# A change to a kernel

A Trainium2 kernel in raw Bass. Each change is traced through the code before it is run; then its result is given, and at the end why.

## The inputs

From the reference program:

~~~python
D_MODEL = 1024
BATCH = 1
SEQ = 256
DEPTH = 1
CONV_A_WIDTH = 512
CONV_A_K = 3
DN_HEADS = 8
DN_DK = 128
DN_DV = 128
DN_CONV_K = 5
CHUNK = 64
DN_QK = DN_HEADS * DN_DK
DN_VW = DN_HEADS * DN_DV
N_BRANCH = 2
D_FF = 2816
N_MOD = 9
EPS = 1e-6
SPLIT_SIZES = (
    CONV_A_WIDTH,
    CONV_A_WIDTH,
    CONV_A_WIDTH,
    2 * DN_QK + DN_VW,
    DN_VW,
    4 * DN_HEADS,
    N_BRANCH * D_MODEL,
)
IN_COLS = sum(SPLIT_SIZES)
SPLIT_OFFSETS = tuple(int(v) for v in np.cumsum(SPLIT_SIZES)[:-1])
DEPTH_2 = 2
N_MIXERS = 2
N_ATTN_LAYERS = (DEPTH_2 + 1) // 2
N_MLSTM_LAYERS = DEPTH_2 // 2
DA_HEADS = 8
DA_HEAD_DIM = 64
DA_V_DIM = 2 * DA_HEAD_DIM
DA_PROJ = 3 * DA_HEADS * 2 * DA_HEAD_DIM
Q_BLOCK = 128
REL_BUCKETS = 32
REL_MAX_DIST = 128
ML_HEADS = 4
ML_V_DIM = D_MODEL // ML_HEADS
ML_QK_DIM = ML_V_DIM // 2
ML_CHUNK = 64
CONV_WIDTH = 4
ML_QK_WIDTH = 2 * ML_HEADS * ML_QK_DIM
ML_V_WIDTH = ML_HEADS * ML_V_DIM
D_FF_2 = 4 * D_MODEL
_drawn_inputs = setup_inputs
def setup_inputs(seed=0):
    out = dict(first_inputs(seed))
    for name, value in second_inputs(seed + 1).items():
        if name != "x":
            out[name + "_2"] = value
    return out
def setup_inputs(seed=0):
    import zlib
    import numpy as np
    out = dict(_drawn_inputs(seed))
    spreads = {}
    factors = {'norm_ffn1': 4.169,
     'dn_norm': 8.0,
     'norm_ffn2': 7.014,
     'attn_lambda_q1_2': 8.0,
     'mlstm_norm_2': 2.844,
     'mlstm_b_i_2': 64.0,
     'mlstm_conv_b_2': 33.446,
     'mlstm_head_norm_2': 3.848}
    for name, (base, spread) in spreads.items():
        noise = np.random.default_rng([zlib.crc32(name.encode()), seed]).standard_normal(out[name].shape)
        drawn = base * np.exp(spread * noise) if base else spread * noise
        out[name] = __import__('jax').numpy.asarray(drawn.astype(out[name].dtype))
    for name, factor in factors.items():
        out[name] = (out[name] * factor).astype(out[name].dtype)
    return out
~~~

## The kernel

This version passes the check below. Parts that the changes do not touch are left out, as marked.

~~~python
from contextlib import ExitStack
import concourse.bass as bass
import numpy as np
from concourse import mybir
F32 = mybir.dt.float32
F32R = mybir.dt.float32r
ALU = mybir.AluOpType
ACT = mybir.ActivationFunctionType
AX = mybir.AxisListType
P = 128
S = 256
D = 1024
# ... lines 13 to 19 left out
CH = 64
# ... lines 21 to 29 left out
HALVES = 4
NRM = dict(ffn1=0, mix=8, ffn2=16, final=24, attn=32, mlstm=40, mlp=48, final2=64)
# ... lines 32 to 37 left out
def constants():
    r = np.arange(P)
    half, loc = r // CH, r % CH
    same = (half[:, None] == half[None, :])
    fwd = same & (loc[:, None] <= loc[None, :])
    bwd = same & (loc[:, None] >= loc[None, :])
    low = (half == 0)
# ... lines 45 to 47 left out
    def compact(m):
        return np.stack([m[t, half[t] * CH + i] for t in range(P)])
# ... lines 50 to 78 left out
    after = np.where(k[None, :] >= q[:, None], 0.0, NEG)
# ... lines 80 to 101 left out
class Plan:
    def __init__(self):
        self.slab, self.slabs, self.loads, self.sums, self.key = {}, [], [], {}, []
        self.uses, self.due = [0, 0, 0, 0], []
        self.shared, self.seen = {}, {0: 0, 1: 0, 10: 0}
    def weight(self, key, w, k0, nk, col, wide=False):
        self.slab[key] = len(self.slabs)
# ... lines 109 to 111 left out
        self.loads += self.due
        self.due = []
    def group(self, *key):
        if key[0] in ("ada", "mod") and key[1] in APART:
            b = 5 if key[0] == "ada" else 6
            at = b - 4
        elif key[0] in PAIRED:
            b, at = (10, 13)[self.uses[3] % 2], 0
            if b == 10:
                self.share(key, {0: (self.uses[0] + 1) // 2, 1: self.uses[0] // 2})
            self.sums[key] = (b, self.uses[3] // 2)
            self.uses[3] += 1
            return
        else:
            b, at = self.uses[0] % 2, 0
            self.share(key, {10: (self.uses[3] + 1) // 2})
        self.sums[key] = (b, self.uses[at] if at else self.uses[0] // 2)
        self.uses[at] += 1
# ... lines 130 to 132 left out
    def ada(self, p, late=True, halves=(0, 1)):
        parts = [("ada", 2 * p + a) for a in halves]
        if late:
            self.due += parts
        else:
            self.loads += parts
        if p not in BY_VECTOR:
            self.group("ada", p)
    def bank(self, *key):
        return self.sums[key]
def make_plan(A):
    plan = Plan()
    w_in = A["w_in"][0]
    for p in (2, 3):
# ... lines 147 to 155 stand in the diff
            plan.group(name, j)
    def ffn(name, up, down):
        ups, downs, mods = ADA[name]
        for i in range(11):
            for t in range(2):
                plan.weight((name, i, t), up, 0, 8, i * SLAB + t * FF)
                plan.group(name, i, t)
            if i in ups:
                plan.ada(ups[i], halves=(0,))
            if i - 1 in ups:
                plan.ada(ups[i - 1], halves=(1,))
            if i - 2 in ups:
                plan.group("mod", ups[i - 2])
            if name == "f2" and i == 0:
                plan.group("mod", 16)
        for g in range(4):
            for q in range(3):
                plan.weight((name + "d", g, q), down, 8 * q, min(8, KF - 8 * q), g * SLAB)
            plan.group(name + "d", g)
            if g in downs:
                plan.ada(downs[g])
            if g in mods:
                plan.group("mod", mods[g])
        if 4 in mods:
            plan.group("mod", mods[4])
    def mlp(name, w1, w2):
        columns(name, w1, 16)
        for g in range(4):
            for q in range(4):
# ... lines 185 to 193 stand in the diff
            plan.group(kind, key)
        elif kind == "ada":
            plan.ada(key)
        elif kind == "mod":
            plan.group("mod", key)
        elif kind == "row":
            pass
        elif kind == "ya":
            plan.weight((kind, key), A["w_a_out"][0], 0, 4, key * 2 * SLAB, True)
            plan.group("ya", key, 0)
            plan.group("ya", key, 1)
        else:
            first = {"b": 0, "c": 512, "v": 1024, "z": 4608, "ga": 5664, "gb": 6688}[kind]
            plan.weight((kind, key), w_in, 0, 8, first + key * SLAB)
            plan.group(kind, key)
    columns("wb", A["w_b_out"][0], 4)
    columns("wo", A["w_out"][0], 4)
    plan.ada(16)
    ffn("f2", A["w_ffn2_up"][0], A["w_ffn2_down"][0])
    for j in AQKV:
        plan.weight(("aqkv", j), A["attn_w_in_2"][0], 0, 8, j * SLAB)
        plan.group("aqkv", j)
    for part in range(2):
        for j in range(2):
            plan.weight(("ao", part, j), A["attn_w_out_2"][0], 4 * part, 4, 2 * j * SLAB, True)
            plan.group("ao", part, j, 0)
            plan.group("ao", part, j, 1)
    mlp("m0", A["mlp_w1_2"][0], A["mlp_w2_2"][0])
    for kind, j in MSLABS:
        plan.weight((kind, j), A["mlstm_w_in_2"][0], 0, 8, (j if kind == "mqk" else 4 + j) * SLAB)
        plan.group(kind, j)
    columns("mo", A["mlstm_w_out_2"][0], 4)
    mlp("m1", A["mlp_w1_2"][1], A["mlp_w2_2"][1])
    return plan
ADA = {"f1": ({0: 4, 2: 5, 4: 6, 6: 7, 8: 8}, {0: 9, 1: 10, 2: 11, 3: 12}, {1: 9, 2: 10, 3: 11, 4: 12}),
       "f2": ({1: 17}, {}, {})}
BY_VECTOR = (4, 5, 6, 7, 8, 17)
BY_TENSOR = (2, 3, 0, 1, 9, 10, 11, 12, 13, 14, 15, 16)
MSLABS = ([("mqk", 0), ("mqk", 2), ("mvo", 0), ("mqk", 1), ("mvo", 1), ("mqk", 3)]
          + [("mvo", j) for j in range(2, 8)])
MSILU = (0, 2, 1, 3)
MT = (7, 2, 4, 3)
AQKV = [0, 4, 1, 5, 8, 9, 2, 6, 3, 7, 10, 11]
PAIRED = ("f1", "f1d", "f2", "f2d", "m0", "m1")
APART = (4, 5, 6, 7, 8, 9, 10, 11, 12, 13, 16, 17)
def turn(p):
    return (p + 2) % 4 if p < 4 else p
def with_ada(items, pairs):
    out = []
    for i, item in enumerate(items):
        out += [("mod", p) for j, p in pairs.items() if i == j + 3]
        out.append(item)
        out += [("row", p) for j, p in pairs.items() if i == j + 1]
        out += [("ada", p) for j, p in pairs.items() if i == j]
    return out
FIRST = [("qkv", (0, 0)), ("z", 0), ("qkv", (0, 1)), ("z", 1)] + [("qkv", (0, j)) for j in range(2, 6)]
FILL = with_ada([("c", 0), ("c", 1)] + [("qkv", (1, j)) for j in range(6)]
                + [("v", 0), ("v", 1), ("z", 2), ("z", 3)]
# ... lines 252 to 258 stand in the diff
HEADSTART = 15
def build(nc, A, out):
    ctx = ExitStack()
    KB = 1024
    reserved = 16 * KB
    end = 224 * KB - reserved
    plan = make_plan(A)
    def at(name, shape, dt, offset):
        size = 4 * int(np.prod(shape[1:]))
        assert offset + size <= end, (name, offset, size)
        return nc.alloc_sbuf_tensor_at(name, shape, dt, offset=reserved + int(offset)).ap()
    with ctx:
# ... lines 271 to 400 left out
        def s(name):
            if name not in SEM:
                SEM[name] = ctx.enter_context(nc.semaphore(name))
            return SEM[name]
# ... lines 405 to 411 left out
        LAST = len(plan.slabs) - 1
# ... lines 413 to 429 left out
        def arrived(e, what):
            i = load_of[what]
            e.wait_ge(raw_loaded[i % SLOTS], 16 * (i // SLOTS) + 16)
            return i % SLOTS
        def raw_half(n, h):
            w, k0, nk, col, wide = plan.slabs[n]
            r = load_of[("weight", n)] % SLOTS
            if wide:
                return raw4[r][:, :, h * SLAB:(h + 1) * SLAB], 4
# ... lines 439 to 452 stand in the diff
            return 5 if h in (5, 7) else 7
        def mod_at(i):
            return modc[:, i * KD:(i + 1) * KD]
        def gain_at(name):
            if name == "attn":
                return gcol[:, 2 * KD:3 * KD]
            o = {"mlp0": NRM["mlp"], "mlp1": NRM["mlp"] + 8}.get(name) or NRM[name]
            return prm[:, o:o + KD]
        NORMS = ["ffn1", "mix", "ffn2", "attn", "mlp0", "mlstm", "mlp1", "final2"]
        SPLIT = NORMS[:-1]
        LATE = NORMS[3:]
        MID = {"f1": 0, "f2": 11, "m0": 22, "m1": 38}
        @block.sync
        def _(sp):
            def load(i):
                kind, n = plan.loads[i]
                r = i % SLOTS
                if i >= SLOTS:
                    before, m = plan.loads[i - SLOTS]
                    if before == "ada":
                        p, a = divmod(m, 2)
                        if p in BY_VECTOR:
                            sp.wait_ge(s("row_sums"), 2 * BY_VECTOR.index(p) + a + 1)
                        else:
                            sp.wait_ge(s("ada_sums"), 2 * BY_TENSOR.index(p) + a + 1)
# ... lines 478 to 481 left out
                if kind == "ada":
# ... lines 483 to 524 left out
        def _(pool):
            pool.memset(cpad, 0.0).then_inc(s("cpad_zero"), 1)
            for n in range(LAST + 1):
                for h in ((0, 1) if by_pool(n) else (1,)):
                    src, k = raw_half(n, h)
                    half = (2 * n + h) % HALVES
                    pool.wait_ge(hi_ready, 2 * n + h + 1)
                    for kt in range(k):
                        pool.tensor_tensor(w_lo[half][:, kt, :], src[:, kt, :], w_hi[half][:, kt, :].bitcast(F32),
                                           ALU.subtract).then_inc(low_ready(n, h)[0], 1)
        @block.tensor
        def _(pe):
            def open_bank(*key):
                b, before = plan.bank(*key)
                if before:
                    pe.wait_ge(bank_free[b], before)
                for other, n in plan.shared.get(key, ()):
                    pe.wait_ge(bank_free[other], n)
                return b
            def ada_sums(p, halves=(0, 1)):
                b = open_bank("ada", p) if 0 in halves else plan.bank("ada", p)[0]
                for a in halves:
                    r = arrived(pe, ("ada", 2 * p + a))
                    for k in range(4):
                        mm = pe.matmul(bank(b)[32 * k:32 * k + 32, :], cpad[:, 4 * a + k, :], raw4[r][:, k, :],
                                       start=(a == 0), stop=(a == 1), skip_group_check=True)
                    mm.then_inc(s("ada_sums"), 1)
            def mod_sums(p):
                if p in BY_VECTOR:
                    pe.wait_ge(s("row_sums"), 2 * BY_VECTOR.index(p) + 2)
                else:
                    b, before = plan.bank("ada", p)
                    pe.wait_ge(bank_free[b], before + 1)
                b = open_bank("mod", p)
                for q in range(4):
                    mm = pe.matmul(bank(b)[:, q:q + 1], row_at(p)[:, q * P:(q + 1) * P], cs("ones")[:, 0:1],
                                   start=True, stop=True, skip_group_check=True)
                mm.then_inc(s("mod_sums"), 1)
            def half(n, h, b, hl, first, last, ready=None):
                w, k0, nk, col, wide = plan.slabs[n]
                i = (2 * n + h) % HALVES
                sem, count = low_ready(n, h)
                ks = range(0, 4) if wide else kparts(nk)[h]
                if h == 0:
                    pe.wait_ge(sem, count)
                by_tile = ready and ready[2] == 1
                for m, kt in [(m, kt) for kt in ks for m in range(2)] if by_tile else [(m, kt) for m in range(2) for kt in ks]:
                    if m == 0 and h:
                        pe.wait_ge(sem, count - (ks.stop - 1 - kt))
                    if m == 0 and ready and kt % ready[2] == 0:
                        pe.wait_ge(ready[0], ready[1] + (k0 + kt) // ready[2] + 1)
                    x, y = (w[i][:, kt - ks.start, m * P:(m + 1) * P] for w in (w_hi, w_lo))
                    z = hl(k0 + kt)
                    if b >= 10:
                        o = bank(b - 10 + m)
                        pe.matmul(two(b - 10 + m), x, z, start=(first and kt == ks.start), stop=False,
                                  skip_group_check=True)
                        mm = pe.matmul(o[:, 0:S], y, z[:, 0, :], start=False, stop=(last and kt == ks.stop - 1),
                                       skip_group_check=True)
                        continue
                    for q, (a, c) in enumerate(((x, 0), (x, 1), (y, 0))):
                        mm = pe.matmul(bank(b)[:, m * S:(m + 1) * S], a, z[c] if type(z) is tuple else z[:, c, :],
                                       start=(first and m == 0 and kt == ks.start and q == 0),
                                       stop=(last and kt == ks.stop - 1 and q == 2), skip_group_check=True)
                mm.then_inc(halves_done, 1)
            U, MIDS = (lambda k: u_hl[:, k]), (lambda k: mid_hl[:, :, k])
            MH = lambda k: (m_hl[0][:, k, :], m_hl[1][:, k, :])
            def slab(key, group, hl, q=0, nq=1, ready=None):
                n = plan.slab[key]
                b = open_bank(*group) if q == 0 else plan.bank(*group)[0]
                half(n, 0, b, hl, q == 0, False, ready)
# ... lines 596 to 601 stand in the diff
            def squares(norm, tiles=(0, 1, 6, 7)):
                v = NORMS.index(norm)
                if 0 in tiles:
                    pe.wait_ge(s("sum_ready"), v + 1)
                for k in (0, 1) if norm in LATE[:-1] else tiles:
                    if k == 6:
                        pe.wait_ge(s("sq_ready"), 4 * v + 4)
                    last = k == (1 if norm in LATE[:-1] else 7)
                    if norm == "final2":
                        for t in range(2):
                            mm = pe.matmul(bank(2)[:, t:t + 1], uf[:, k, t * P:(t + 1) * P], cs("ones")[:, 0:1],
                                           start=(k == 0 and t == 0), stop=last, skip_group_check=True)
                        continue
                    mm = pe.matmul(bank(2)[:, 0:S], cs("ones"), uf[:, k, :], start=(k == 0), stop=last,
                                   skip_group_check=True)
                    if norm == "attn":
                        mm = pe.matmul(bank(2)[:, S:2 * S], cs("ones"), sq2[0][:, k, :], start=False, stop=last,
                                       skip_group_check=True)
                if 6 in tiles:
                    mm.then_inc(s("ss_ready"), 1)
            def ffn(name, norm, then):
                ups, downs, mods = ADA[name]
# ... lines 624 to 630 stand in the diff
                        mod_sums(16)
                for g in range(4):
                    for q in range(3):
                        slab((name + "d", g, q), (name + "d", g), MIDS, q, 3, (s("mid_ready"), MID[name], 2))
                    if g in mods:
# ... lines 636 to 645 stand in the diff
                for j in range(n):
                    slab((name, j), (name, j), hl, ready=ready if j == 0 else None)
                    if due and j == 0:
                        squares(due)
                if pair:
                    squares(then, (0, 1))
                    ada_sums(pair, (0,))
                    squares(then, (6, 7))
                    ada_sums(pair, (1,))
            def turned_out(c):
# ... lines 656 to 662 left out
            def mlp(name, norm, then):
                columns(name, 16, U, u_ready(norm), due=norm)
# ... lines 665 to 668 left out
                        turned_out(g - 1)
            pe.wait_ge(s("c_ready"), 1)
            ada_sums(2)
            pe.wait_ge(s("consts_in"), 16)
            pe.wait_ge(s("x_in"), 16)
            for k in range(KD):
                for t in range(2):
                    mm = pe.transpose(bank(3 + k // 2)[:, (k % 2) * S + t * P:(k % 2) * S + (t + 1) * P],
                                      x_tm[:, t, k * P:(k + 1) * P], cs("ident"))
# ... lines 678 to 696 stand in the diff
                    if kind == "ada":
                        ada_sums(key)
                    elif kind == "mod":
                        mod_sums(key)
                    elif kind == "row":
                        pass
                    elif kind == "ya":
                        for h in range(2):
                            b = open_bank("ya", key, h)
                            pe.wait_ge(s("ya_ready"), 2)
                            half(plan.slab[(kind, key)], h, b, lambda k: ya_hl[:, k], True, True)
                            yield
                    else:
                        b = open_bank(kind, key)
                        first = u_ready("mix") if (kind, key) == FIRST[0] else None
                        for h in range(2):
                            half(plan.slab[(kind, key)], h, b, U, h == 0, h == 1, first)
                            yield
            def mixer():
                pieces = fill_pieces(FIRST + FILL)
# ... lines 717 to 725 stand in the diff
                    if i == 9:
                        mod_sums(13)
                for b, key in ((5, ("ada", 13)), (6, ("mod", 13))):
                    pe.wait_ge(bank_free[b], plan.bank(*key)[1] + 1)
                for hh in range(2):
                    def fill(place):
                        for _ in range(FILLS[hh].get(place, 0)):
                            next(pieces)
                    delta(hh, fill)
# ... lines 735 to 737 left out
                columns("wb", 4, U, (s("yb_ready"), 0, 4))
                columns("wo", 4, (lambda k: mg_hl[:, k]), (s("mg_ready"), 0, 2), then="ffn2", pair=16)
# ... lines 740 to 762 left out
            def delta(hh, fill):
# ... lines 764 to 795 left out
                def over(rows, n):
                    return rows if n < 2 else SIDES[1 - SIDES.index(rows)]
# ... lines 798 to 883 left out
            def attention():
# ... lines 885 to 984 left out
                for i, j in enumerate(AQKV):
                    b = open_bank("aqkv", j)
                    for h in range(2):
                        half(plan.slab[("aqkv", j)], h, b, U, h == 0, h == 1, u_ready("attn") if i == 0 else None)
                        after(2 * i + h)
                    if i == 0:
                        squares("attn")
                for part in range(2):
                    for c in range(4):
                        b = open_bank("ao", part, c // 2, c % 2)
                        half(plan.slab[("ao", part, c // 2)], c % 2, b, lambda k: a_hl[k // 4][:, k % 4], True, True,
# ... lines 996 to 998 left out
            def mlstm():
# ... lines 1000 to 1067 left out
                def after(t):
                    if t == 1:
                        squares("mlstm")
# ... lines 1071 to 1098 left out
                        product(3)
                    elif t == 20:
                        turned(1)
                    elif t == 22:
                        turned(2)
                    elif t == 23:
                        turned(3)
                for i, key in enumerate(MSLABS):
                    b = open_bank(*key)
                    for h in range(2):
# ... lines 1109 to 1118 stand in the diff
            attention()
            mlp("m0", "mlp0", "mlstm")
            mlstm()
            mlp("m1", "mlp1", "final2")
            squares("final2")
            turned_out(3)
        @block.scalar
        def _(act):
            chain = Chain(act, s("act_order"))
            link = chain.link
            def split_hi(n, h):
                if n > LAST:
                    return
                t = 2 * n + h
                if h == 0:
                    arrived(act, ("weight", n))
                if t >= HALVES:
                    act.wait_ge(halves_done, t - HALVES + 1)
                src, k = raw_half(n, h)
                act.copy(w_hi[t % HALVES][:, 0:k, :], src).then_inc(hi_ready, 1)
            def ahead(n):
                split_hi(n + 1, 0)
                split_hi(n + 1, 1)
# ... lines 1142 to 1149 left out
            def row_out(p):
                b, before = plan.bank("ada", p)
                act.wait_ge(s("ada_sums"), 2 * BY_TENSOR.index(p) + 2)
                if turn(p) >= 2:
                    act.wait_ge(s("mod_sums"), turn(p) - 1)
                act.copy(row_at(p), bank(b)).then_inc(bank_free[b], 1)
            def table(f):
                act.activation(act_mark, cc[:, 1:2], f)
            def norm(name):
                v = NORMS.index(name)
                act.wait_ge(s("ss_ready"), v + 1)
                act.activation(rms, bank(2)[:, 0:S], ACT.Sqrt, scale=1.0 / D, bias=cc[:, 0:1]).then_inc(s("rms_ready"), 1)
                if name in LATE:
# ... lines 1163 to 1175 stand in the diff
                    act.wait_ge(s("uf_ready"), first + k + 1)
                    act.activation(u_hi[:, k, :], uf[:, k, :], ACT.Identity, bias=mod_at(shift)[:, k:k + 1])\
                        .then_inc(s("u_hi_ready"), 1)
            def fresh(name, key, c):
                b, before = plan.bank(*key)
                act.wait_ge(bank_free[b], before + 1)
                g = gain_at(name)
                for k in (2 * c, 2 * c + 1):
                    op = act.activation((hg if name == "final2" else u_hi)[:, k, :], hT[:, k, :], ACT.Copy, scale=g[:, k:k + 1])
# ... lines 1185 to 1194 left out
            def ffn(name, norm_name, then):
                ups, downs, mods = ADA[name]
                if name == "f1":
# ... lines 1198 to 1204 left out
                for i in range(11):
                    a, b = (name, i, 0), (name, i, 1)
                    if a != ("f2", 0, 0):
# ... lines 1208 to 1213 left out
                    act.wait_ge(bank_free[ba], before_a + 1)
                    act.activation(sil, mt2, ACT.Silu).then_inc(s("sil_ready"), 1)
                    low_out(b)
                mid(10)
                table(ACT.Sqrt)
                for g in range(4):
                    for q in range(3):
                        ahead(plan.slab[(name + "d", g, q)])
                        if q == 0 and g - 1 in downs:
# ... lines 1223 to 1233 stand in the diff
                b, _ = plan.bank(*key)
                filled(key)
                op = act.copy(dst, two(b)) if f is None else act.activation(dst, two(b), f)
                op.then_inc(bank_free[b], 1)
            act.dma_start(cact, A["c"].rearrange("a (k p) -> p (a k)", p=P)).then_inc(s("c_in"), 16)
            act.dma_start(x_tm, A["x"][0].rearrange("(t p) d -> p t d", p=P)).then_inc(s("x_in"), 16)
            rows = []
            for n, a in (("ffn1", A["norm_ffn1"][0]), ("mix", A["norm_mix"][0]), ("ffn2", A["norm_ffn2"][0]),
                         ("final", A["norm_final"]), ("attn", A["attn_norm_2"][0]), ("mlstm", A["mlstm_norm_2"][0]),
# ... lines 1243 to 1257 left out
            act.wait_ge(s("cpad_zero"), 1)
            act.activation(cpad[:, :, 0:1], cact[:, :, None], ACT.Silu).then_inc(s("c_ready"), 1)
            for j, r, n, a in rows[4:]:
                act.dma_start(prow[r:r + n, j, :], a).then_inc(s("params_in"), 16)
            act.dma_start(onehot, A["consts2"][:, 0:384]).then_inc(s("bias_in"), 16)
            act.dma_start(relt[0:BUCKETS, :], A["rel_bias_2"]).then_inc(s("bias_in"), 16)
            act.wait_ge(s("cc_set"), 1)
            table(ACT.Sqrt)
            row_out(2)
# ... lines 1267 to 1277 stand in the diff
                act.wait_ge(s("conv_done"), n + 1)
                t = 8 * (j // 2) + HG * hh + 2 * (j % 2)
                for p in range(2):
                    x = cacc[n % 2].rearrange("q k (c t) -> q k c t", c=4)[:, :, p:4 - p:3 - 2 * p, :]
                    y = qkv[:, t:t + 2, p * P:(p + 1) * P]
                    op = act.activation(y.rearrange("q k (c t) -> q k c t", c=2), x, ACT.Silu)
                op.then_inc(s("silu_done"), 1)
            def take(kind, key, after):
                if kind == "qkv":
# ... lines 1287 to 1316 left out
            def fill_pieces(items):
                before, after = None, None
                for kind, key in items:
                    if kind in ("ada", "row", "mod"):
                        if kind == "row":
                            row_out(key)
                        continue
                    n = plan.slab[(kind, key)]
                    if (kind, key) != FIRST[0]:
                        split_hi(n + 1, 0)
# ... lines 1327 to 1330 left out
                    if (kind, key) != FIRST[0]:
                        split_hi(n + 1, 1)
# ... lines 1333 to 1339 left out
            def mixer():
                norm("mix")
                act.wait_ge(s("pads_zero"), 1)
                act.wait_ge(s("abc_in"), 64)
                pieces = fill_pieces(FIRST + FILL)
                for i in range(HEADSTART):
                    next(pieces)
                    if i == 0:
                        act.wait_ge(s("u_ready"), 8 * SPLIT.index("mix") + 8)
                        for k in range(KD):
                            op = act.activation(uf[:, k, :], uf[:, k, :], ACT.Identity, bias=mod_at(3)[:, k:k + 1])
# ... lines 1351 to 1356 stand in the diff
                                       bank(3)[:, 0:64].rearrange("p (a b) -> p a b", a=2)[:, :, 0:16], ACT.Sigmoid)\
                            .then_inc(s("beta_ready"), 1)
                        act.activation(tk(TE, 16), abc[:, 0:2, :].rearrange("p a b -> p (a b)"), ACT.Exp)\
                            .then_inc(s("a_exps"), 1)
                        act.wait_ge(s("sp_abs"), 1)
                        link(act.activation(tk(TAB), tk(TAB), ACT.Exp, scale=-1.0))
                        act.activation(tk(TAB), tk(TAB), ACT.Ln, bias=cc[:, 2:3]).then_inc(s("sp_ln"), 1)
                    if i == 7:
                        act.wait_ge(s("g_ps"), 1)
# ... lines 1366 to 1390 left out
                ahead(plan.slab[("f2", 0, 0)])
# ... lines 1392 to 1471 left out
            def attention():
# ... lines 1473 to 1568 left out
                for c in range(4):
                    if c in (1, 2):
                        split_hi(first + 16, c - 1)
# ... lines 1572 to 1660 left out
            ffn("f1", "ffn1", "mix")
            mixer()
            ffn("f2", "ffn2", "attn")
# ... lines 1664 to 1675 left out
        def _(dve):
# ... lines 1677 to 1682 left out
            def ahead(n):
                if n >= LAST or by_pool(n + 1):
                    return
                src, k = raw_half(n + 1, 0)
                half = (2 * n + 2) % HALVES
                dve.wait_ge(hi_ready, 2 * n + 3)
                dve.tensor_tensor(w_lo[half][:, 0:k, :], src, w_hi[half][:, 0:k, :].bitcast(F32), sub)\
                    .then_inc(low_ready(n + 1, 0)[0], 1)
            def filled(key):
                dve.wait_ge(halves_done, 2 * plan.slab[key] + 2)
            def mod_out(p):
                b, before = plan.bank("mod", p)
                dve.wait_ge(s("mod_sums"), turn(p) + 1)
                dve.tensor_tensor(modc[:, 4 * p:4 * p + 4], bank(b)[:, 0:4], prm[:, B_ADA + 4 * p:B_ADA + 4 * p + 4], add)\
                    .then_inc(bank_free[b], 1)
                dve.wait_ge(bank_free[b], before + 1)
            def rows(p, a):
                done = 2 * BY_VECTOR.index(p) + a
                r = arrived(dve, ("ada", 2 * p + a))
                if a == 0:
                    dve.wait_ge(s("mod_sums"), turn(p) - 1)
# ... lines 1704 to 1718 left out
            def summed(name, c):
                if c == 0 or c == 3 and name not in LATE[:-1]:
                    return
                dve.wait_ge(s("sq_ready"), 4 * NORMS.index(name) + c + 1)
# ... lines 1723 to 1725 left out
                if c == (3 if name in LATE[:-1] else 2):
# ... lines 1727 to 1729 left out
            MODS = {"ffn1": 0, "mix": 3, "ffn2": 6}
# ... lines 1731 to 1736 left out
            def root(name):
                dve.wait_ge(s("rms_ready"), [n for n in NORMS if not n.startswith("mlp")].index(name) + 1)
                link(dve.reciprocal(rstd, rms))
            def low(name, c):
                dve.wait_ge(s("u_hi_ready"), 8 * SPLIT.index(name) + 2 * c + 2)
                g = gain_at(name)
                for k in (2 * c, 2 * c + 1):
                    op = dve.scalar_tensor_tensor(u_lo[:, k, :], hT[:, k, :], g[:, k:k + 1], u_hi[:, k, :].bitcast(F32), mul, sub)
                op.then_inc(s("u_ready"), 2)
            def scaled(g, k):
                dve.scalar_tensor_tensor(uf[:, k, :], hT[:, k, :], g[:, k:k + 1], rstd, mul, mul).then_inc(s("uf_ready"), 1)
            def shifted_low(name, k):
                dve.wait_ge(s("u_hi_ready"), 8 * SPLIT.index(name) + k + 1)
                dve.scalar_tensor_tensor(u_lo[:, k, :], uf[:, k, :], mod_at(MODS[name])[:, k:k + 1],
# ... lines 1751 to 1757 stand in the diff
                    if k:
                        shifted_low(name, k - 1)
                shifted_low(name, KD - 1)
            def before_ups(key):
                b, n = plan.bank(*key)
                return sum(1 for k, v in plan.sums.items() if v[0] == b and v[1] < n and not k[0].endswith("d"))
            def total(key, dst):
                b, before = plan.bank(*key)
                dve.wait_ge(s(f"low_out{b}"), before_ups(key) + 1)
# ... lines 1767 to 1770 left out
            def residual(key, c, then, gate=None, factor=None):
# ... lines 1772 to 1786 left out
                            x = two(b - 10 + m)[:, part, :]
                            op = dve.scalar_tensor_tensor(hT[:, k, :], x, gate[:, k:k + 1], hT[:, k, :], mul, add)
                        if part == 0:
                            link(op)
                op.then_inc(bank_free[b], 1)
                dve.wait_ge(bank_free[b], before + 1)
                if then not in LATE or then == "final2":
                    square(c)
            def ffn(name, norm_name, gate, then):
# ... lines 1796 to 1801 stand in the diff
                def mid_low(i):
                    dve.wait_ge(s("mid_hi_ready"), MID[name] + i + 1)
                    sl = slice(2 * i, 2 * i + 2)
                    dve.tensor_tensor(mid_lo[:, sl, :], mt, mid_hi[:, sl, :].bitcast(F32), sub)\
                        .then_inc(s("mid_ready"), 1)
                for i in range(11):
                    a, b = (name, i, 0), (name, i, 1)
                    row = rows(ups[i - 1], 1) if i - 1 in ups else rows(ups[i], 0) if i in ups else iter(())
                    if a != ("f2", 0, 0):
# ... lines 1811 to 1819 left out
                    dve.wait_ge(s("sil_ready"), {"f1": 0, "f2": 11}[name] + i + 1)
                    dve.tensor_tensor(mt, sil, sil2, mul).then_inc(s("mid_f"), 1)
                    next(row, None)
                    if i - 2 in ups:
                        mod_out(ups[i - 2])
                    if name == "f2" and i == 1:
                        mod_out(16)
                mid_low(10)
                link(dve.tensor_scalar(gcol[:, KD:2 * KD], mod_at(gate), 0.5, None, mul))
                for g in range(4):
                    for q in range(3):
                        ahead(plan.slab[(name + "d", g, q)])
                        if q == 1 and g - 1 in mods:
                            mod_out(mods[g - 1])
                        if q == 1 and g and then in LATE:
# ... lines 1835 to 1839 left out
                if then in LATE:
                    low(then, 3)
                if 3 in mods:
                    mod_out(mods[3])
# ... lines 1844 to 1849 left out
            for c in (1, 2):
                summed("ffn1", c)
            dve.wait_ge(s("prm_T"), 1)
            dve.tensor_copy(prm[:, 0:ROWS1], bank(7)[:, 0:ROWS1])
            dve.tensor_copy(prm[:, P:P + ROWS2], bank(7)[:, P:P + ROWS2])
            link(dve.tensor_copy(prm[:, 2 * P:2 * P + ROWS3], bank(7)[:, 2 * P:2 * P + ROWS3]))
            dve.tensor_tensor(gain_at("attn"), prm[:, NRM["final"]:NRM["final"] + KD], prm[:, NRM["attn"]:NRM["attn"] + KD], mul)
            mod_out(2)
            mod_out(3)
            g = gains("ffn1")
            root("ffn1")
# ... lines 1861 to 1867 stand in the diff
                if low is not None:
                    ya_low(low)
                if kind == "ya":
                    ya_out(key, 1)
                    return None
                b, before = plan.bank(kind, key)
                if kind == "qkv":
                    hh, j = key
                    n = 6 * hh + j
# ... lines 1877 to 1923 left out
            def fill_pieces(items):
                before, low, due, rest = None, None, None, None
                for kind, key in items:
                    if kind in ("ada", "row", "mod"):
                        if kind == "mod":
                            due = key
                        continue
                    if (kind, key) != FIRST[0]:
# ... lines 1932 to 1948 left out
                    if due is not None:
                        mod_out(due)
                        due = None
# ... lines 1952 to 1960 left out
            def mixer():
                dve.wait_ge(s("consts_rest"), 16)
                norm("mix")
                mod_out(12)
# ... lines 1965 to 1968 left out
                pieces = fill_pieces(FIRST + FILL)
                for i in range(HEADSTART):
# ... lines 1971 to 1980 left out
                    if i == 12:
                        mod_out(13)
# ... lines 1983 to 2005 left out
                for j in range(4):
                    ahead(plan.slab[("wo", j)])
                    if j > 1:
                        summed("ffn2", j - 1)
                    filled(("wo", j))
                    residual(("wo", j), j, "ffn2", mod_at(5))
# ... lines 2012 to 2186 left out
            def mlp(name, norm_name, then):
# ... lines 2188 to 2192 left out
                for j in range(16):
# ... lines 2194 to 2201 left out
                    if j == 1:
                        dve.wait_ge(s("ss_ready"), NORMS.index(norm_name) + 1)
# ... lines 2204 to 2360 left out
            def mlstm():
                IG, X, T, LF, AR, CM, NCM, EM, ONE = range(9)
                row = lambda k: rows2[0:4, k, :]
                def take(i):
                    kind, j = MSLABS[i]
                    if kind == "mqk":
                        evict((kind, j), pad2[MSILU.index(j) % 2][:, :, 3:3 + S], rstd)
# ... lines 2368 to 2402 left out
                    dve.tensor_tensor(x[:, 0:S], rowp, cs2("after"), add)
                    dve.tensor_tensor(x[:, S:S + P], rowp[:, P:S], cs2("after")[:, 0:P], add).then_inc(s("m_d"), 1)
# ... lines 2405 to 2504 left out
            ffn("f1", "ffn1", 2, "mix")
            mixer()
            ffn("f2", "ffn2", 8, "attn")
# ... lines 2508 to 2537 left out
~~~

## The check

Each version is built for the chip and then run in the instruction-level simulator with its race detector on. The run must end, and the outputs must be finite and agree with the reference within bounds. A version can fail by a data race, a semaphore race, a deadlock, NaN or inf, wrong values, a read of memory that it has not written, or a refusal by the build. The simulator fills memory that was never written with NaN and refuses most reads of bytes that still belong to an earlier tile.

## Change 1, to the kernel above

~~~diff
--- before.py
+++ after.py
@@ -147,9 +147,11 @@
         plan.ada(p, False)
     for p in (2, 3):
         plan.group("mod", p)
-    for p in (0, 1):
-        plan.ada(p, False)
-        plan.group("mod", p)
+    plan.ada(0, False)
+    plan.group("mod", 0)
+    plan.ada(1, False, halves=(0,))
+    plan.due = [("ada", 3)]
+    plan.group("mod", 1)
     def columns(name, w, n, col=0):
         for j in range(n):
             plan.weight((name, j), w, 0, 8, col + j * SLAB)
@@ -185,9 +187,10 @@
                 plan.weight((name + "d", g, q), w2, 8 * q, 8, g * SLAB)
             plan.group(name + "d", g)
     ffn("f1", A["w_ffn1_up"][0], A["w_ffn1_down"][0])
-    plan.ada(13)
-    plan.group("mod", 13)
     for kind, key in FIRST + FILL:
+        if (kind, key) == FIRST[1]:
+            plan.ada(13)
+            plan.group("mod", 13)
         if kind == "qkv":
             hh, j = key
             plan.weight((kind, key), w_in, 0, 8, 1536 + 1024 * (j // 2) + 512 * hh + SLAB * (j % 2))
@@ -252,7 +255,7 @@
                 + [(k, j) for k in ("gb", "b") for j in range(2)] + [("gb", 2), ("gb", 3)]
                 + [("ga", j) for j in range(4)] + [("ya", 0), ("ya", 1)], {13: 14, 16: 15})
 TAPS = (("gb", 0), ("gb", 1))
-BY_POOL = ()
+BY_POOL = (FIRST[1],)
 EACH = {**{f"{x}{i}": 1 for x in "pl" for i in range(5)}, **{f"s{n}{x}": 1 for x in "ab" for n in range(1, 4)},
         "a1": 1, "a1b": 1, "a2": 1, "a5": 1, "e0": 1}
 FILLS = ({**EACH, **{f"s{n}c": 1 for n in range(3)}, "e": 2}, {**EACH, "e": 1})
@@ -439,14 +442,14 @@
             ks = kparts(nk)[h]
             return raw[r][:, ks.start:ks.stop, :], len(ks)
         def by_pool(n):
-            return n <= LAST and plan.key[n][0] in BY_POOL
+            return n <= LAST and plan.key[n] in BY_POOL
         by_vector = [n for n in range(len(plan.slabs)) if not by_pool(n)]
         by_gpsimd = [n for n in range(len(plan.slabs)) if by_pool(n)]
         def low_ready(n, h):
             if h:
                 return s("lo_ready1"), sum(raw_half(m, 1)[1] for m in range(n + 1))
             if by_pool(n):
-                return s("lo_ready_pool"), by_gpsimd.index(n) + 1
+                return s("lo_ready_pool"), 4 * by_gpsimd.index(n) + 4
             return s("lo_ready0"), by_vector.index(n) + 1
         OUT_BANKS = ((5, 7), (4, 6))
         def product_bank(h):
@@ -596,6 +599,13 @@
                 half(n, 1, b, hl, False, q == nq - 1, ready)
             def u_ready(norm):
                 return s("u_ready"), 8 * SPLIT.index(norm), 1
+            def first_slab(ready):
+                n = plan.slab[("f1", 0, 0)]
+                b = open_bank("f1", 0, 0)
+                half(n, 0, b, U, True, False, ready)
+                ada_sums(1, (1,))
+                mod_sums(1)
+                half(n, 1, b, U, False, True, ready)
             def warm(n):
                 for _ in range(n):
                     pe.matmul(bank(7), cs("ident"), cst[:, 0:512], start=True, stop=True, skip_group_check=True)
@@ -624,7 +634,10 @@
                 ready = u_ready(norm)
                 for i in range(11):
                     for t in range(2):
-                        slab((name, i, t), (name, i, t), U, ready=ready if i == 0 else None)
+                        if (name, i, t) == ("f1", 0, 0):
+                            first_slab(ready)
+                        else:
+                            slab((name, i, t), (name, i, t), U, ready=ready if i == 0 else None)
                     if i - 2 in ups:
                         mod_sums(ups[i - 2])
                     if name == "f2" and i == 0:
@@ -636,10 +649,11 @@
                         mod_sums(mods[g])
                     if g == 3 and then not in LATE:
                         squares(then, (0, 1))
-                    if g in downs:
+                        ada_sums(downs[g], (0,))
+                        squares(then, (6, 7))
+                        ada_sums(downs[g], (1,))
+                    elif g in downs:
                         ada_sums(downs[g])
-                if then not in LATE:
-                    squares(then, (6, 7))
                 if 4 in mods:
                     mod_sums(mods[4])
             def columns(name, n, hl, ready=None, then=None, due=None, pair=None):
@@ -678,19 +692,19 @@
                 if k % 2:
                     mm.then_inc(s("x_T"), 1)
             ada_sums(3)
-            squares("ffn1")
             pe.wait_ge(s("params_in"), 16 * NPAR)
             for j, rows in enumerate((ROWS1, ROWS2, ROWS3)):
                 mm = pe.transpose(bank(7)[:, j * P:j * P + rows], prow[0:rows, j, :], cs("ident")[0:rows, 0:rows])
             mm.then_inc(s("prm_T"), 1)
             mod_sums(2)
+            squares("ffn1")
             mod_sums(3)
+            ada_sums(0)
             pe.wait_ge(s("bias_in"), 32)
             pe.matmul(bank(6)[0:8, 0:384], relt[0:BUCKETS, :], onehot[0:BUCKETS, :], start=True, stop=True)\
                 .then_inc(s("brow_ps"), 1)
-            for p in range(2):
-                ada_sums(p)
-                mod_sums(p)
+            mod_sums(0)
+            ada_sums(1, (0,))
             follow = Follow(pe, s)
             def fill_pieces(items):
                 for kind, key in items:
@@ -717,9 +731,11 @@
                 pe.wait_ge(s("consts_rest"), 16)
                 for i in range(HEADSTART):
                     next(pieces)
+                    if i == 1:
+                        ada_sums(13)
                     if i == 3:
                         gates()
-                    if i == 5:
+                    if i == 6:
                         spread(0)
                     if i == 7:
                         gate_sums()
@@ -1109,10 +1125,8 @@
                         half(plan.slab[key], h, b, U, h == 0, h == 1, u_ready("mlstm") if i == 0 else None)
                         after(2 * i + h)
                 columns("mo", 4, lambda k: MH(k), (s("m_ready"), 0, 2), then="mlp1")
-            warm(4)
             ffn("f1", "ffn1", "mix")
-            ada_sums(13)
-            warm(2)
+            warm(1)
             mixer()
             warm(3)
             ffn("f2", "ffn2", "attn")
@@ -1163,13 +1177,19 @@
                     return
                 if name == "ffn2":
                     row_out(16)
+                if name == "mix":
+                    row_out(12)
+                    split_hi(plan.slab[FIRST[1]], 0)
                 shifted(name)
                 if name == "mix":
-                    row_out(13)
+                    split_hi(plan.slab[FIRST[1]], 1)
             def shifted(name):
                 first = 8 * SPLIT.index(name)
                 shift = {"ffn1": 0, "mix": 3, "ffn2": 6}[name]
                 for k in range(KD):
+                    if name == "ffn1" and k == 4:
+                        row_out(1)
+                        split_hi(0, 1)
                     if name == "ffn1" and k % 4 == 0:
                         b, before = plan.bank("mod", k // 4)
                         act.wait_ge(bank_free[b], before + 1)
@@ -1223,11 +1243,6 @@
                             row_out(downs[g - 1])
                         if q == 1 and g and then in LATE:
                             fresh(then, (name + "d", g - 1), g - 1)
-                if then == "mix":
-                    split_hi(plan.slab[FIRST[0]] + 1, 0)
-                    split_hi(plan.slab[FIRST[0]] + 1, 1)
-                if 3 in downs:
-                    row_out(downs[3])
                 if then in LATE:
                     fresh(then, (name + "d", 3), 3)
             def evict(key, dst, f=None):
@@ -1267,11 +1282,10 @@
             row_out(3)
             act.wait_ge(s("ss_ready"), 1)
             act.activation(rms, bank(2)[:, 0:S], ACT.Sqrt, scale=1.0 / D, bias=cc[:, 0:1]).then_inc(s("rms_ready"), 1)
+            row_out(0)
             act.wait_ge(s("brow_ps"), 1)
             link(act.copy(brow, bank(6)[0:8, 0:384]))
-            row_out(0)
-            row_out(1)
-            ahead(-1)
+            split_hi(0, 0)
             follow = Follow(act, s)
             def silu(hh, j):
                 n = 6 * hh + j
@@ -1351,6 +1365,8 @@
                         op.then_inc(s("uf_full"), 1)
                     if i == 1:
                         act.dma_start(bias_dram, brow[:, None, :].broadcast_to([8, P, 384])).then_inc(s("brow_out"), 16)
+                    if i == 2:
+                        row_out(13)
                     if i == 3:
                         act.wait_ge(s("ba_ps"), 1)
                         act.activation(tk(TB).rearrange("p (a b) -> p a b", a=2),
@@ -1751,7 +1767,8 @@
                                          u_hi[:, k, :].bitcast(F32), add, sub).then_inc(s("u_ready"), 1)
             def norm(name):
                 g = gains(name)
-                ahead(plan.slab[FIRST[0] if name == "mix" else ("f2", 0, 0)])
+                if name == "ffn2":
+                    ahead(plan.slab[("f2", 0, 0)])
                 root(name)
                 for k in range(KD):
                     scaled(g, k)
@@ -1796,6 +1813,8 @@
                 ups, downs, mods = ADA[name]
                 if name == "f1":
                     for k in range(KD):
+                        if k == 4:
+                            mod_out(1)
                         shifted_low(norm_name, k)
                 else:
                     norm(norm_name)
@@ -1861,7 +1880,6 @@
             for k in range(KD):
                 scaled(g, k)
             mod_out(0)
-            mod_out(1)
             ahead(-1)
             follow = Follow(dve, s)
             def take(kind, key, low):
~~~

### Trace

1. Hunks in order.
   - Plan head: parts 0 and 1 are unrolled; `("ada", 3)` (part 1, half 1) is loaded late through `due`.
   - The calls `plan.ada(13)` and `plan.group("mod", 13)` move from before `FIRST[0]` to `FIRST[1]`.
   - `BY_POOL = (FIRST[1],)`; `by_pool` compares whole keys; the pool count becomes `4 * index + 4` on `lo_ready_pool`.
   - New `first_slab`: half 0 of slab `("f1", 0, 0)`, then `ada_sums(1, (1,))`, `mod_sums(1)`, half 1. It is called in PE `ffn`.
   - The last f1 down group splits `ada_sums(12)` around `squares`.
   - PE head: `squares("ffn1")` and part 0's sums move; only half 0 of part 1 remains.
   - PE mixer: `ada_sums(13)` at i == 1, `spread(0)` at i == 6.
   - PE warm-ups are removed or shortened.
   - ACT `norm`/`shifted`: `row_out(12)`, the split of `FIRST[1]`, and `row_out(1)` and `split_hi(0, 1)` at k == 4.
   - ACT ffn tail loses the split and `row_out(downs[3])`; ACT head is reordered; `row_out(13)` moves to i == 2.
   - DVE: `ahead` in `norm` only for ffn2, `mod_out(1)` at k == 4, head loses `mod_out(1)`.

2. Pool counts. The pool issues `.then_inc(low_ready(n, h)[0], 1)` once per `kt`. Slab `("z", 0)` has nk = 8, and the formula takes four tiles in half 0, so the count is 4. `by_gpsimd` has one entry, so 4 * 0 + 4 = 4, as PE's `pe.wait_ge(sem, count)` needs. `by_vector` omits the slab, and DVE's `ahead` returns when `by_pool(n + 1)`. Operands are SBUF, legal for GPSIMD. Is `w_lo` overwritten early? The pool waits on `hi_ready` at 2n + h + 1, and ACT's `split_hi` first waits on `halves_done`. This closes.

3. Split of `FIRST[0]` and `FIRST[1]`. `ahead` of the last f1 down slab splits `FIRST[0]`. The removed pair for `FIRST[0] + 1` reappears in `norm("mix")`, halves 0 and 1 around `shifted`. Half 1 waits until slab n - 2, `("f1d", 3, 2)`, is finished, which precedes the squares on PE. Each half is split once.

4. Part 12. PE: `ada_sums(12, (0,))`, squares 6 and 7 (raising `ss_ready`), `ada_sums(12, (1,))`, then `mod_sums(12)`. ACT needs `ss_ready` before `norm` reaches `row_out(12)`, which waits for `ada_sums`; `mod_sums(12)` waits for that `bank_free[5]`. The order is acyclic.

5. Part 13. Loads come after weight `FIRST[1]`; PE sums it at i == 1, ACT copies it at i == 2, PE `mod_sums(13)` is at i == 9 and DVE `mod_out(13)` at i == 12. Its banks, 5 and 6, are outside the pair 0 and 1 (`APART`). The slot of weight `FIRST[1]` is released by splitting work, which does not depend on `ada_sums(13)`; the exact release lines (478 to 481) are left out.

6. Head order for part 0. PE does `ada_sums(3)`, the parameter transposes, `mod_sums(2)`, squares, `mod_sums(3)`, `ada_sums(0)`, the relation-bias matmul, `mod_sums(0)`, `ada_sums(1, (0,))`. ACT does the rms root, `row_out(0)`, then `brow`. `BY_TENSOR` starts 2, 3, 0, 1, so the `ada_sums` counts are 2, 4, 6, 7 in issue order. No cycle here.

7. Which banks do parts 0 to 3 take? `APART` begins at 4, and "ada"/"mod" are not in `PAIRED`, so the last branch runs: `b, at = self.uses[0] % 2, 0`. Group order and `uses[0]`:
   - ada 2: 0, bank 0; ada 3: 1, bank 1
   - mod 2: 2, bank 0; mod 3: 3, bank 1
   - ada 0: 4, bank 0; mod 0: 5, bank 1
   - ada 1: 6, bank 0; mod 1: 7, bank 1.

   After these `uses[0]` is 8. The next group is `("f1", 0, 0)`, in `PAIRED` with `uses[3] = 0`, so b = 10. In `half`, `b >= 10` uses `bank(b - 10 + m)` and `two(b - 10 + m)`, m = 0, 1: the physical banks 0 and 1.

8. What does opening bank 10 wait for? The plan calls `self.share(key, {0: (self.uses[0] + 1) // 2, 1: self.uses[0] // 2})`, which is {0: 4, 1: 4}. The body of `share` is left out, but `seen` starts at `{0: 0, 1: 0, 10: 0}`, no earlier group names banks 0 or 1 as others, and `open_bank` runs `for other, n in plan.shared.get(key, ()): pe.wait_ge(bank_free[other], n)`. So PE must see `bank_free[0] >= 4` and `bank_free[1] >= 4`.

9. Who raises them? Bank 0: `row_out(2)`, `mod_out(2)`, `row_out(0)`, `row_out(1)`. Bank 1: `row_out(3)`, `mod_out(3)`, `mod_out(0)`, `mod_out(1)`. The fourth increment of each belongs to part 1.

10. Is part 1 finished before PE opens the slab? `first_slab` begins with `b = open_bank("f1", 0, 0)`; `ada_sums(1, (1,))` and `mod_sums(1)` come two lines later on the same PE stream. Before the open PE has raised `ada_sums` to 7. ACT's `row_out(1)` waits `s("ada_sums"), 2 * BY_TENSOR.index(p) + 2` = 2 * 3 + 2 = 8. So `bank_free[0]` stops at 3. DVE's `mod_out(1)` waits `mod_sums` at turn(1) + 1 = 4; PE has issued parts 2, 3 and 0, so it stops at 3, and `bank_free[1]` stops at 3. PE waits for ACT and DVE, which wait for matmuls behind that wait. In the old code both parts' sums preceded `ffn`, so the wait could be met.

11. Could the hidden `share` leave the wait out? Then half 0 would open an accumulation in banks 0 and 1 while part 1's half 0 still sits in bank 0. Per the Trainium skill's PSUM page, a `first_mm` matmul clears the bits of its whole bank on the written quadrants and overwrites its outputs, so the open part-1 sum would be spoiled; and `mod_sums(1)` with `start=True` would clear the slab's bits in bank 1. Neither reading gives a correct run. The printed counts, though, call for the wait.

12. Remaining places. ACT at k == 4 issues `row_out(1)` before `split_hi(0, 1)` and the DVE twin issues `mod_out(1)`; both block as in step 10, so ACT never finishes `shifted("ffn1")` either. Removed `warm` calls wrote bank 7 only and took no waits with them.

13. Weighing: the pool counts, parts 12 and 13 and the head order close. The bank wait in `first_slab` cannot be met on any schedule, because its fourth increments depend on PE work queued behind it. The forecast is a deadlock at the first f1 slab, before any output is produced.

Verdict before the run: it deadlocks (chance of passing: 4 in 100).

### Result

The version deadlocked.

~~~text
DeadlockException: Deadlock detected!
simulate(): machine quiescent with 18 timeline(s) still parked — deadlock:
  core 0 I-13796: parked on SemWait { wait: SyncWait { sync_type: semaphore, id: 113, ant_name: Some("ada_sums"), wait_mode: sem_ge_imm, wait_value: Some(8), wait_reg: None }, receive_overhead_ns: 4 }
  core 0 I-15939: parked on SemWait { wait: SyncWait { sync_type: semaphore, id: 133, ant_name: Some("mod_sums"), wait_mode: sem_ge_imm, wait_value: Some(4), wait_reg: None }, receive_overhead_ns: 7 }
  core 0 I-1977: parked on SemWait { wait: SyncWait { sync_type: semaphore, id: 104, ant_name: Some("bank_free0"), wait_mode: sem_ge_imm, wait_value: Some(4), wait_reg: None }, receive_overhead_ns: 12 }
  core 0 I-199: parked on SemWait { wait: SyncWait { sync_type: semaphore, id: 115, ant_name: Some("lo_ready1"), wait_mode: sem_ge_imm, wait_value: Some(4), wait_reg: None }, receive_overhead_ns: 0 }
  core 0 I-879: parked on SemWait { wait: SyncWait { sync_type: semaphore, id: 111, ant_name: Some("hi_ready"), wait_mode: sem_ge_imm, wait_value: Some(2), wait_reg: None }, receive_overhead_ns: 35 }
[cut]
~~~

## Trying a fix

Step 10 found it: bank_free0 awaits 4 at the slab's open, while ada_sums awaits 8 and mod_sums awaits 4. Part 1 needs banks outside the pair 0 and 1. Listing it in APART gives it banks 5 and 6 and keeps the interleaving.

~~~diff
--- before.py
+++ after.py
@@ -239,5 +239,5 @@
 AQKV = [0, 4, 1, 5, 8, 9, 2, 6, 3, 7, 10, 11]
 PAIRED = ("f1", "f1d", "f2", "f2d", "m0", "m1")
-APART = (4, 5, 6, 7, 8, 9, 10, 11, 12, 13, 16, 17)
+APART = (1, 4, 5, 6, 7, 8, 9, 10, 11, 12, 13, 16, 17)
 def turn(p):
     return (p + 2) % 4 if p < 4 else p
~~~

The opening counts drop to 3 and 3, which parts 2, 3 and 0 supply; uses[0] falls from 8 to 6, so parity stays. Bank 6 holds brow until ACT's linked copy, which precedes the row_out(1) that mod_sums(1) awaits. Bank 5's transposes are likely read before squares("ffn1"). Left-out waits on banks 5 and 6, or a fault hidden in the mixer, remain the risks; a pass is likelier than not. Chance of passing: 77 in 100.

The patched version passed the check.

The pass confirms that part 1's sums can run between the slab's halves once they have banks 5 and 6; the patched version was not run on a chip. The patch cures the fault and keeps every part of the change. Bank 6's handover from `brow` rests on ACT's order, and bank 5's from the transposes on left-out lines, a guess. Opening the slab after `mod_sums(1)` would lose the interleaving.

## Why change 1 failed

An engine may not wait at a bank's opening for a release that depends on work queued behind that wait. The rule comes from the code's counts and the message. The earlier kernel issued part 1's sums on PE, `row_out(1)` and `mod_out(1)` before the first slab. A chip would hang as well (not run): the Trainium skill's page on hangs lists unsatisfiable semaphore waits as a cause.

The trace in hindsight. Steps 7 to 10 decided it, and they hold. Step 8 relied on the left-out body of `share`, and step 11 weighed the alternative that it might drop the wait; the message settles that the wait on bank 0 is issued.

Step 2 took four tiles for half 0 although `kparts` is left out, and step 5 rested on unprinted slot-release lines. The failing run stopped before either could be judged in full; the patched version's pass leaves no simulator complaint there. No second fault showed.

To carry over. When a producer's work is moved inside a consumer that reuses its PSUM banks, recount the bank-release wait at the consumer's opening and check that none of its increments depends on work queued later on the same engine.
